# Whole-unit hi/lo weight splitting for the expert stream, with recounted ready semaphores

A Trainium2 kernel in raw Bass, reviewed for correctness before it was run.

## The reference

~~~python
import math
import jax, jax.numpy as jnp
from jax import lax
import numpy as np
D_MODEL = 2048
BATCH = 1
SEQ = 256
DEPTH = 2
N_A_LAYERS = DEPTH // 2
N_B_LAYERS = DEPTH - N_A_LAYERS
BLOCK_Q = 128
EPS = 1e-6
SB_HEADS = 16
SB_HEAD_DIM = D_MODEL // SB_HEADS
MLA_HEADS = 16
QK_NOPE = 128
QK_ROPE = 64
V_HEAD = 128
Q_LORA = 512
KV_LORA = 512
ROPE_BASE = 10000.0
PEER_HEADS = 8
N_KEYS = 128
N_EXPERTS = N_KEYS * N_KEYS
PEER_TOPK = 16
PEER_KEY_DIM = 256
PEER_HALF = PEER_KEY_DIM // 2
PEER_CHUNK = 128
kernel_name = 'hybrid_yoco_stickbreak_mla_peer'
def rmsnorm(x, g):
    xf = x.astype(jnp.float32)
    y = xf * lax.rsqrt(jnp.mean(xf * xf, axis=-1, keepdims=True) + EPS)
    return (y * g.astype(jnp.float32)).astype(x.dtype)
def rope(x, positions):
    r = x.shape[-1]
    inv_freq = ROPE_BASE ** (-jnp.arange(0, r, 2, dtype=jnp.float32) / r)
    ang = positions.astype(jnp.float32)[..., None] * inv_freq
    cos = jnp.cos(ang)[:, :, None, :]
    sin = jnp.sin(ang)[:, :, None, :]
    xf = x.astype(jnp.float32)
    x1, x2 = xf[..., : r // 2], xf[..., r // 2:]
    out = jnp.concatenate([x1 * cos - x2 * sin, x2 * cos + x1 * sin], axis=-1)
    return out.astype(x.dtype)
def stick_breaking_attention(h, w_qkv, w_o):
    b, s, _ = h.shape
    q, k, v = jnp.split(h @ w_qkv, 3, axis=-1)
    q = q.reshape(b, s, SB_HEADS, SB_HEAD_DIM)
    k = k.reshape(b, s, SB_HEADS, SB_HEAD_DIM)
    v = v.reshape(b, s, SB_HEADS, SB_HEAD_DIM)
    scale = SB_HEAD_DIM ** -0.5
    outs = []
    for i in range(s // BLOCK_Q):
        lo, hi = i * BLOCK_Q, (i + 1) * BLOCK_Q
        z = jnp.einsum('bqhd,bkhd->bhqk', q[:, lo:hi], k[:, :hi]).astype(jnp.float32) * scale
        causal = jnp.arange(hi)[None, :] < jnp.arange(lo, hi)[:, None]
        log_1m_beta = jnp.where(causal, jax.nn.log_sigmoid(-z), 0.0)
        tail = lax.cumsum(log_1m_beta, axis=3, reverse=True) - log_1m_beta
        a = jnp.where(causal, jnp.exp(jax.nn.log_sigmoid(z) + tail), 0.0)
        outs.append(jnp.einsum('bhqk,bkhd->bqhd', a.astype(v.dtype), v[:, :hi]))
    o = jnp.concatenate(outs, axis=1).reshape(b, s, SB_HEADS * SB_HEAD_DIM)
    return o @ w_o
def mla_shared_kv(x, positions, kv_norm_g, w_dkv, kv_latent_g, w_ukv):
    b, s, _ = x.shape
    h = rmsnorm(x, kv_norm_g)
    ckv = h @ w_dkv
    c = rmsnorm(ckv[..., :KV_LORA], kv_latent_g)
    k_rope = rope(ckv[..., None, KV_LORA:], positions)[:, :, 0, :]
    kv = (c @ w_ukv).reshape(b, s, MLA_HEADS, QK_NOPE + V_HEAD)
    return kv[..., :QK_NOPE], k_rope, kv[..., QK_NOPE:]
def mla_attention(h, positions, k_nope, k_rope, v, w_dq, q_latent_g, w_uq, w_o):
    b, s, _ = h.shape
    cq = rmsnorm(h @ w_dq, q_latent_g)
    q = (cq @ w_uq).reshape(b, s, MLA_HEADS, QK_NOPE + QK_ROPE)
    q_nope = q[..., :QK_NOPE]
    q_rope = rope(q[..., QK_NOPE:], positions)
    scale = (QK_NOPE + QK_ROPE) ** -0.5
    outs = []
    for i in range(s // BLOCK_Q):
        lo, hi = i * BLOCK_Q, (i + 1) * BLOCK_Q
        sc = (jnp.einsum('bqhd,bkhd->bhqk', q_nope[:, lo:hi], k_nope[:, :hi])
              + jnp.einsum('bqhr,bkr->bhqk', q_rope[:, lo:hi], k_rope[:, :hi])).astype(jnp.float32) * scale
        causal = jnp.arange(hi)[None, :] <= jnp.arange(lo, hi)[:, None]
        p = jax.nn.softmax(jnp.where(causal, sc, -jnp.inf), axis=-1)
        outs.append(jnp.einsum('bhqk,bkhd->bqhd', p.astype(v.dtype), v[:, :hi]))
    o = jnp.concatenate(outs, axis=1).reshape(b, s, MLA_HEADS * V_HEAD)
    return o @ w_o
def peer_ffn(h, w_q, keys_1, keys_2, expert_u, expert_v):
    b, s, d = h.shape
    q = (h @ w_q).reshape(b, s, PEER_HEADS, 2, PEER_HALF)
    s1 = jnp.einsum('bshd,hkd->bshk', q[..., 0, :], keys_1).astype(jnp.float32)
    s2 = jnp.einsum('bshd,hkd->bshk', q[..., 1, :], keys_2).astype(jnp.float32)
    v1, i1 = lax.top_k(s1, PEER_TOPK)
    v2, i2 = lax.top_k(s2, PEER_TOPK)
    cand_sc = (v1[..., :, None] + v2[..., None, :]).reshape(b, s, PEER_HEADS, PEER_TOPK * PEER_TOPK)
    cand_id = (i1[..., :, None] * N_KEYS + i2[..., None, :]).reshape(b, s, PEER_HEADS, PEER_TOPK * PEER_TOPK)
    top_sc, pos = lax.top_k(cand_sc, PEER_TOPK)
    ids = jnp.take_along_axis(cand_id, pos, axis=-1)
    g = jax.nn.softmax(top_sc, axis=-1).astype(h.dtype)
    n_sel = PEER_HEADS * PEER_TOPK
    n_chunks = (b * s) // PEER_CHUNK
    hc = h.reshape(n_chunks, PEER_CHUNK, d)
    idc = ids.reshape(n_chunks, PEER_CHUNK, n_sel)
    gc = g.reshape(n_chunks, PEER_CHUNK, n_sel)
    def chunk_fn(args):
        hx, idx, gx = args
        u = jnp.take(expert_u, idx, axis=0)
        act = jax.nn.gelu(jnp.einsum('ced,cd->ce', u, hx), approximate=False)
        vv = jnp.take(expert_v, idx, axis=0)
        return jnp.einsum('ce,ced->cd', gx * act, vv)
    out = lax.map(chunk_fn, (hc, idc, gc))
    return out.reshape(b, s, d)
def setup_inputs(seed: int = 0) -> dict:
    key = jax.random.key(seed)
    ks = jax.random.split(key, 24)
    def nrm(k, shape, scale):
        return jax.random.normal(k, shape, jnp.float32) * scale
    def gain(k, shape):
        return 1.0 + 0.01 * jax.random.normal(k, shape, jnp.float32)
    x = jax.random.normal(ks[0], (BATCH, SEQ, D_MODEL), jnp.float32)
    offsets = jax.random.randint(ks[1], (BATCH, 1), 0, 1024, dtype=jnp.int32)
    positions = (jnp.arange(SEQ, dtype=jnp.int32)[None, :] + offsets).astype(jnp.int32)
    return {
        'x': x,
        'positions': positions,
        'sb_norm_g': gain(ks[2], (N_A_LAYERS, D_MODEL)),
        'sb_w_qkv': nrm(ks[3], (N_A_LAYERS, D_MODEL, 3 * SB_HEADS * SB_HEAD_DIM), D_MODEL ** -0.5),
        'sb_w_o': nrm(ks[4], (N_A_LAYERS, SB_HEADS * SB_HEAD_DIM, D_MODEL), (SB_HEADS * SB_HEAD_DIM) ** -0.5),
        'kv_norm_g': gain(ks[5], (D_MODEL,)),
        'mla_w_dkv': nrm(ks[6], (D_MODEL, KV_LORA + QK_ROPE), D_MODEL ** -0.5),
        'mla_kv_latent_g': gain(ks[7], (KV_LORA,)),
        'mla_w_ukv': nrm(ks[8], (KV_LORA, MLA_HEADS * (QK_NOPE + V_HEAD)), KV_LORA ** -0.5),
        'mla_norm_g': gain(ks[9], (N_B_LAYERS, D_MODEL)),
        'mla_w_dq': nrm(ks[10], (N_B_LAYERS, D_MODEL, Q_LORA), D_MODEL ** -0.5),
        'mla_q_latent_g': gain(ks[11], (N_B_LAYERS, Q_LORA)),
        'mla_w_uq': nrm(ks[12], (N_B_LAYERS, Q_LORA, MLA_HEADS * (QK_NOPE + QK_ROPE)), Q_LORA ** -0.5),
        'mla_w_o': nrm(ks[13], (N_B_LAYERS, MLA_HEADS * V_HEAD, D_MODEL), (MLA_HEADS * V_HEAD) ** -0.5),
        'peer_norm_g': gain(ks[14], (DEPTH, D_MODEL)),
        'peer_w_q': nrm(ks[15], (DEPTH, D_MODEL, PEER_HEADS * PEER_KEY_DIM), D_MODEL ** -0.5),
        'peer_keys_1': nrm(ks[16], (DEPTH, PEER_HEADS, N_KEYS, PEER_HALF), PEER_HALF ** -0.5),
        'peer_keys_2': nrm(ks[17], (DEPTH, PEER_HEADS, N_KEYS, PEER_HALF), PEER_HALF ** -0.5),
        'peer_u': nrm(ks[18], (DEPTH, N_EXPERTS, D_MODEL), D_MODEL ** -0.5),
        'peer_v': nrm(ks[19], (DEPTH, N_EXPERTS, D_MODEL), PEER_HEADS ** -0.5),
        'final_norm_g': gain(ks[20], (D_MODEL,)),
    }
def reference(x, positions, sb_norm_g, sb_w_qkv, sb_w_o, kv_norm_g, mla_w_dkv, mla_kv_latent_g,
              mla_w_ukv, mla_norm_g, mla_w_dq, mla_q_latent_g, mla_w_uq, mla_w_o, peer_norm_g,
              peer_w_q, peer_keys_1, peer_keys_2, peer_u, peer_v, final_norm_g):
    k_nope = k_rope = v_shared = None
    for layer in range(DEPTH):
        if layer < N_A_LAYERS:
            x = x + stick_breaking_attention(rmsnorm(x, sb_norm_g[layer]), sb_w_qkv[layer], sb_w_o[layer])
        else:
            if layer == N_A_LAYERS:
                k_nope, k_rope, v_shared = mla_shared_kv(x, positions, kv_norm_g, mla_w_dkv,
                                                         mla_kv_latent_g, mla_w_ukv)
            j = layer - N_A_LAYERS
            x = x + mla_attention(rmsnorm(x, mla_norm_g[j]), positions, k_nope, k_rope, v_shared,
                                  mla_w_dq[j], mla_q_latent_g[j], mla_w_uq[j], mla_w_o[j])
        x = x + peer_ffn(rmsnorm(x, peer_norm_g[layer]), peer_w_q[layer], peer_keys_1[layer],
                         peer_keys_2[layer], peer_u[layer], peer_v[layer])
    return rmsnorm(x, final_norm_g)
_drawn_inputs = setup_inputs
def setup_inputs(seed=0):
    import zlib
    import numpy as np
    out = dict(_drawn_inputs(seed))
    spreads = {}
    factors = {'kv_norm_g': 7.324,
     'mla_kv_latent_g': 7.757,
     'mla_norm_g': 8.0,
     'mla_q_latent_g': 8.0,
     'final_norm_g': 5.738}
    for name, (base, spread) in spreads.items():
        noise = np.random.default_rng([zlib.crc32(name.encode()), seed]).standard_normal(out[name].shape)
        drawn = base * np.exp(spread * noise) if base else spread * noise
        out[name] = __import__('jax').numpy.asarray(drawn.astype(out[name].dtype))
    for name, factor in factors.items():
        out[name] = (out[name] * factor).astype(out[name].dtype)
    return out
~~~

## The kernel before

This version passed the check below.

Parts that the change does not touch are left out, as marked.

~~~python
from contextlib import ExitStack
import numpy as np
import concourse.bass as bass
from concourse import mybir
F32 = mybir.dt.float32
F32R = mybir.dt.float32r
U32 = mybir.dt.uint32
I32 = mybir.dt.int32
F16 = mybir.dt.float16
BF16 = mybir.dt.bfloat16
ALU = mybir.AluOpType
ACT = mybir.ActivationFunctionType
AX = mybir.AxisListType
P = 128
D = 2048
S = 256
NC_TOK = S // P
KT = D // P
HEADS = 16
LORA = 512
LT = LORA // P
ROPE = 64
HALF_ROPE = ROPE // 2
PEER_HEADS = 8
TOPK = 16
NKEYS = 128
EPS = 1e-6
UNIT = 2048
HALF = UNIT // 2
RAW_SLOTS = 4
HALF_SLOTS = 4
LEAD = 2
TILES = NKEYS
GROUP = 4
GROUPS = TILES // GROUP
QUARTERS = D // 512
LINE = 512
STAGED = 2 * GROUP
ROUTE_AT = 2
DECODE_AT = ROUTE_AT + 3 * 8
SCATTER_AT = 26
ZERO_STORES = NKEYS // GROUP
EXP_TILE = 12
SP_LEAD = 6
FINAL_PIECES = 4
STEPS = HEADS + 3
ML_SLOTS = 20
ML_LAG = 2
ML_TURNED = 8
ML_OUTS = {9: (0, 1), 10: (2, 3), 11: (4, 5), 12: (6, 7), 13: (8, 9), 15: (10, 11), 17: (12, 13), 18: (14,), 19: (15,)}
WEIGHT_SLOTS = 5
UNSCALED = 6
ANGLES_AT = 10
XT_PIECES = 4
SB_SCALE = 128 ** -0.5
MLA_SCALE = (128 + ROPE) ** -0.5
NEG = -1e30
N_CONSTS = 10
TWO_PI_PARTS = (6.28125, 0.0019350051879882812, 3.0199159795074593e-07)
PI_BELOW = 3.1415925
ROUND = 1.5 * 2.0 ** 23
PHASE_UNITS = [("qk", 32), ("v", 16), ("wo", 16), ("wq0", 16), ("peer0", 2 * TILES),
               ("c", 4), ("rope", 1), ("dq", 4), ("kn", 4), ("uqr", 2), ("uqn", 4), ("mv", 4),
               ("mwo", 16), ("wq1", 16), ("peer1", 2 * TILES)]
PHASE_A = [("qk", 32), ("stick", 16), ("wq0", 16), ("peer0", TILES), ("kr", 1), ("ct", 2),
           ("kn", 8), ("uqn", 8), ("wq1", 16), ("peer1", TILES)]
PHASE_B = [("v", 4), ("wo", 4), ("c", 1), ("dq", 1), ("uqr", 2), ("mv", 4), ("mwo", 4)]
PHASE_C = [("inv_sb", 1), ("stick", 16), ("rows_p0", 8), ("inv_p0", 1), ("wq0", 16), ("rows_kv", 8),
# ... lines 69 to 81 left out
G_LKV = 5 * KT
G_LQ = G_LKV + LT
N_GAINS = G_LQ + LT
# ... lines 85 to 121 left out
class Steps:
    def __init__(self, engine, semaphore):
        self.engine, self.semaphore, self.count = engine, semaphore, 0
    def do(self, instruction):
        instruction.then_inc(self.semaphore, 1)
        self.count += 1
    def sync(self):
        self.engine.wait_ge(self.semaphore, self.count)
def build_program(nc, x, x_t, positions, stream, keys, gains, final_g, inv_freq, out):
    with ExitStack() as ctx:
        def sem(name):
            return ctx.enter_context(nc.semaphore(name))
        def sb(name, shape, dt=F32):
            return ctx.enter_context(nc.sbuf_tensor(name, shape, dt))
# ... lines 136 to 154 left out
        KB = 1024
# ... lines 156 to 170 left out
        LIVE = 3 * P
# ... lines 172 to 222 left out
        bank = [ctx.enter_context(nc.psum_tensor(f"bank{i}", [P, 512], F32)) for i in range(8)]
# ... lines 224 to 230 left out
        w_dram = [nc.dram_tensor(f"w_rows{k}", (NKEYS, P, S), F32, kind="Internal").ap() for k in range(2)]
        a_dram = [nc.dram_tensor(f"act_rows{k}", (GROUPS, P, GROUP * S), F32, kind="Internal").ap() for k in range(2)]
# ... lines 233 to 294 left out
        GRANTED = 2
        def halves(n0):
            for j in range(2):
                h = 2 * n0 + j
                yield j, h % HALF_SLOTS, h // HALF_SLOTS
        def gpsimd_takes(n0, s):
            if weight_gains(n0) is not None:
                return False
            if any(U0[f"peer{k}"] + SCATTER_AT <= n0 < U0[f"peer{k}"] + TILES for k in range(2)):
                return False
            if U0["kn"] + 2 <= n0 < U0["mwo"]:
                return s % 2 == 1
            busy = any(U0[f"wq{k}"] + LEAD <= n0 < U0[f"peer{k}"] + SCATTER_AT for k in range(2))
            return s % 2 == 1 if busy else s == HALF_SLOTS - 1
        def unit_done(engine, n0):
            *_, (_, s, k) = halves(n0)
            engine.wait_ge(used[s], k + 1)
        block = ctx.enter_context(nc.Block())
        @block.sync
        def _(sp):
            sp.dma_start(gain_t[:], gains).then_inc(gains_in, 16)
            def load_xt(i):
                kts = slice(i * KT // XT_PIECES, (i + 1) * KT // XT_PIECES)
                sp.dma_start(xt_in[:, kts, :], x_t[:, kts, :]).then_inc(xt_landed[i], 16)
            def load(n0):
                if n0 >= RAW_SLOTS:
                    for j, s, k in halves(n0 - RAW_SLOTS):
                        sp.wait_ge(lo_ready[s], k + 1)
                slot = n0 % RAW_SLOTS
                sp.dma_start(raw[:, slot, :], stream[n0]).then_inc(raw_in[slot], 16)
            load_xt(0)
            load(0)
            for i in range(1, XT_PIECES):
                load_xt(i)
            load(1)
            for c in range(NC_TOK):
                sp.dma_start(x_res[:, c, :], x[c * P:(c + 1) * P, :]).then_inc(x_in[c], 16)
                load(2 + c)
            sp.dma_start(pos_i[:], positions).then_inc(boot, 16)
            sp.dma_start(invf[:], inv_freq.to_broadcast([P, HALF_ROPE])).then_inc(boot, 16)
            def store_zeros(k, g):
                if g == 0:
                    sp.wait_ge(zeros_set, k + 1)
                sp.dma_start(w_dram[k][GROUP * g:GROUP * (g + 1)].rearrange("h p t -> p h t"), zeros[k][:]).then_inc(
                    zeroed[k], 16)
            for n in range(2 + NC_TOK, N_UNITS):
                load(n)
                k, some = zero_store(n)
                for g in some:
                    store_zeros(k, g)
            for i in range(FINAL_PIECES):
                c, at = final_piece(i)
                sp.wait_ge(final_ready, i + 1)
                sp.dma_start(out[c * P:(c + 1) * P, at], xn[:, c, at]).then_inc(stored, 16)
            sp.wait_ge(stored, 16 * FINAL_PIECES)
        @block.gpsimd
        def _(pool):
            pool.memset(ident[:], 0.0).then_inc(consts, 1)
            pool.memset(neg_upper[:], 0.0).then_inc(consts, 1)
            pool.memset(ones[:], 1.0).then_inc(consts, 1)
            pool.memset(not_below[:], 0.0).then_inc(consts, 1)
            pool.wait_ge(consts, 4)
            pool.affine_select(out=ident[:], in_=ident[:], compare_op=ALU.not_equal, fill=1.0, base=0,
                               pattern=[[-1, P]], channel_multiplier=1).then_inc(consts, 1)
            pool.wait_ge(consts, 5)
            pool.affine_select(out=neg_upper[:], in_=neg_upper[:], compare_op=ALU.is_ge, fill=NEG, base=0,
                               pattern=[[-1, P]], channel_multiplier=1).then_inc(consts, 1)
            for b in (0, 2):
                pool.affine_select(out=not_below[:, b, :], in_=not_below[:, b, :], compare_op=ALU.is_gt, fill=NEG,
                                   base=0, pattern=[[-1, P]], channel_multiplier=1).then_inc(consts, 1)
            pool.tensor_copy(ident_b[:], ident[:]).then_inc(consts, 1)
            pool.iota(token[:], pattern=[[P, NC_TOK]], base=0, channel_multiplier=1,
                      allow_small_or_imprecise_dtypes=True).then_inc(consts, 1)
            pool.memset(zeros[0][:], 0.0).then_inc(zeros_set, 1)
            def split_lo(n0):
                for j, s, k in halves(n0):
                    if gpsimd_takes(n0, s) and n0 < N_UNITS:
                        pool.wait_ge(hi_ready[s], k + 1)
                        pool.tensor_tensor(lo[:, s, :], raw[:, n0 % RAW_SLOTS, j * HALF:(j + 1) * HALF],
                                           hi[:, s, :].bitcast(F32), ALU.subtract).then_inc(lo_ready[s], 1)
            def split_range(first, last):
                for n in range(first, last):
                    split_lo(n)
            def scatter(layer):
                pool.wait_ge(zeroed[layer], 16 * ZERO_STORES)
                pool.wait_ge(sel_ready, layer + 1)
                rows = w_dram[layer].rearrange("i p t -> (i p t)").unsqueeze(1)
                for h in range(PEER_HEADS):
                    if h >= 1:
                        pool.wait_ge(scattered[h - 1], 16 * NC_TOK * TOPK * (layer + 1))
                    for c in range(NC_TOK):
                        for k in range(TOPK * h, TOPK * (h + 1)):
                            pool.indirect_dma_start(
                                rows, bass.IndirectOffsetOnAxis(ap=place_u[:, c, k:k + 1], axis=0), gate[:, c, k:k + 1],
                                None, compute_op=ALU.add).then_inc(scattered[h], 16)
            split_range(0, U0["peer0"] + 4)
            pool.wait_ge(stds, 2)
            pool.memset(zeros[1][:], 0.0).then_inc(zeros_set, 1)
            split_range(U0["peer0"] + 4, U0["peer0"] + SCATTER_AT)
            scatter(0)
            split_range(U0["peer0"] + SCATTER_AT, U0["peer1"] + SCATTER_AT)
            scatter(1)
            split_range(U0["peer1"] + SCATTER_AT, N_UNITS)
        @block.scalar
        def _(act):
            steps = Steps(act, act_step)
            def split_hi(n0, parts=(0, 1)):
                if n0 >= N_UNITS:
                    return
                slot = n0 % RAW_SLOTS
                act.wait_ge(raw_in[slot], 16 * (n0 // RAW_SLOTS + 1))
                if n0 == U0["rope"]:
                    act.wait_ge(rope_scaled, 1)
                for j, s, k in halves(n0):
                    if j not in parts:
                        continue
                    if k > 0:
                        act.wait_ge(used[s], k)
                    half = raw[:, slot, j * HALF:(j + 1) * HALF]
                    pieces = gain_pieces(n0, j)
                    if pieces is None:
                        act.activation(hi[:, s, :], half, ACT.Copy).then_inc(hi_ready[s], 1)
                    else:
                        for col, at in pieces:
                            ins = act.activation(hi[:, s, at], half[:, at], ACT.Copy, scale=gain_t[:, col:col + 1])
                        ins.then_inc(hi_ready[s], 1)
            def split_range(first, last):
                for n in range(first, last):
# ... lines 423 to 436 left out
            def rows_hi(phase, f, col):
                idx = C0[phase] + f
                act.wait_ge(c_full, idx + 1)
                if col is None:
                    act.activation(act_t[:, 2 * f:2 * f + 2, 0, :], ps_c[idx % 2][:].rearrange("p (k t) -> p k t", k=2),
                                   ACT.Copy).then_inc(gain_hi, 1)
                    return
                for k in range(2):
# ... lines 445 to 456 left out
            def copy_heads(dst, h, idx, n, j):
                (_, s, k) = list(halves(n))[j]
                act.wait_ge(used[s], k + 1)
                act.activation(dst[:, h:h + 2, :].rearrange("p h t -> p (h t)"), ps_a[idx % 2][:],
                               ACT.Copy).then_inc(a_free, 1)
            def square_block(q):
                for c in range(NC_TOK):
# ... lines 464 to 499 left out
            def load_group(layer, g):
# ... lines 501 to 507 left out
                act.dma_start(w_part[g % 2][:], w_dram[layer][GROUP * g:GROUP * (g + 1)].rearrange(
                    "h p t -> p h t")).then_inc(aw_in[g % 2], 16)
            def peer(layer):
                base, out0 = U0[f"peer{layer}"], U0[f"peer{layer}"] + TILES
                a0 = A0[f"peer{layer}"]
# ... lines 513 to 516 left out
                def coefficients_hi(g):
                    act.wait_ge(weighted, layer * GROUPS + g + 1)
                    if g >= 2:
                        unit_done(act, out0 + GROUP * (g - 1) - 1)
                    act.activation(wa[g % 2][:, :, 0, :], acts[g % 2][:], ACT.Copy).then_inc(wa_hi, 1)
                act.preload_act_table_set("gelu_and_others")
                for j in range(TILES):
# ... lines 524 to 581 left out
            def head_hi(h):
                act.wait_ge(o_full, h + 1)
                act.activation(ot_t[:, 0, h, :], ps_head[:, 0:S], ACT.Copy).then_inc(ot_hi, 1)
            for i in range(STEPS):
                n = U0["v"] + i + LEAD
# ... lines 587 to 607 left out
                if 2 <= i <= HEADS + 1:
                    g = i - 2
                    act.wait_ge(c_full, C0["stick"] + g + 1)
                    if g >= WEIGHT_SLOTS:
                        act.wait_ge(o_full, g - WEIGHT_SLOTS + 1)
                    act.activation(st_w[:, g % WEIGHT_SLOTS, :], ps_sums[:, 0:LIVE], ACT.Copy).then_inc(c_free, 1)
                split_hi(n, parts=(1,))
            output_product("wo", "rows_p0", G_P0, begun=STEPS - HEADS)
# ... lines 616 to 664 left out
            def latent_hi(h):
                act.wait_ge(mo_full, h + 1)
                act.activation(ot_t[:, 0, h, :], ps_a[h % 2][:, 0:S], ACT.Copy).then_inc(mo_hi, 1)
            for s in range(ML_SLOTS):
                n, j = slot_unit(s)
                outs = ML_OUTS.get(s, ())
                nb = n - U0["mv"]
                if s == ML_LAG:
                    for f in range(4):
                        act.wait_ge(qr_full, f + 1)
                        act.activation(qr_t[:, 2 * f:2 * f + 2, :].rearrange("p h t -> p (h t)"), ps_rope[f][:],
                                       ACT.Copy).then_inc(qr_copied, 1)
                if j == 0 and 1 <= nb <= 4:
                    unit_done(act, n - 1)
                    act.activation(mv_tok[:, 1, 512 * (nb - 1):512 * nb], ps_b[0][1][:], ACT.Copy).then_inc(mv_half, 1)
                for h in outs[0:1]:
                    latent_hi(h)
# ... lines 682 to 694 left out
                if h is not None:
# ... lines 696 to 698 left out
                    act.activation(ml_pt[:, h % ML_TURNED, :], ps_turned[h % 2][:, 0:LIVE],
                                   ACT.Copy).then_inc(ml_copied, 1)
                if n < U0["mv"]:
                    q = n - U0["uqn"]
# ... lines 703 to 705 left out
            routing(1)
            peer(1)
            for c in range(NC_TOK):
                for q in range(QUARTERS):
                    at = slice(512 * q, 512 * (q + 1))
                    act.wait_ge(v_added, 2 * QUARTERS + c * QUARTERS + q + 1)
                    steps.do(act.activation(xn[:, c, at], x_res[:, c, at], ACT.Square,
                                            accum_out=square_parts[:, c, q:q + 1]))
                steps.sync()
                steps.do(act.activation(act_t[:, 0, 0, 0:QUARTERS], square_parts[:, c, :], ACT.Copy,
                                        accum_out=stat[:, c:c + 1]))
                steps.sync()
                act.activation(stat[:, c:c + 1], stat[:, c:c + 1], ACT.Sqrt, bias=eps_t[:, 0:1],
                               scale=1.0 / D).then_inc(stds, 1)
        @block.vector
        def _(dve):
            steps = Steps(dve, dve_step)
            def split_lo(n0, parts=(0, 1)):
                for j, s, k in halves(n0):
                    if not gpsimd_takes(n0, s) and n0 < N_UNITS and j in parts:
                        dve.wait_ge(hi_ready[s], k + 1)
                        half = raw[:, n0 % RAW_SLOTS, j * HALF:(j + 1) * HALF]
                        pieces = gain_pieces(n0, j)
                        if pieces is None:
                            dve.tensor_tensor(lo[:, s, :], half, hi[:, s, :].bitcast(F32),
                                              ALU.subtract).then_inc(lo_ready[s], 1)
                        else:
                            for col, at in pieces:
                                ins = dve.scalar_tensor_tensor(
                                    out=lo[:, s, at], in0=half[:, at], scalar=gain_t[:, col:col + 1],
                                    in1=hi[:, s, at].bitcast(F32), op0=ALU.mult, op1=ALU.subtract)
                            ins.then_inc(lo_ready[s], 1)
            def sum_halves(dst, idx):
                dve.tensor_reduce(dst, ps_a[idx % 2][:].rearrange("p (w t) -> p t w", w=2), AX.X,
# ... lines 740 to 774 left out
            def rows_lo(phase, f, col):
# ... lines 776 to 778 left out
                if col is None:
                    dve.tensor_tensor(act_t[:, 2 * f:2 * f + 2, 1, :],
                                      ps_c[idx % 2][:].rearrange("p (k t) -> p k t", k=2),
                                      act_t[:, 2 * f:2 * f + 2, 0, :].bitcast(F32), ALU.subtract).then_inc(c_free, 1)
                    return
                for k in range(2):
# ... lines 785 to 897 left out
            def start_decoding(layer):
# ... lines 899 to 902 left out
                dve.tensor_tensor(e, rows, rows[:, :, 0:1].to_broadcast([P, NC_TOK * PEER_HEADS, TOPK]),
                                  ALU.subtract).then_inc(soft_in, 1)
                flat = sel_p[:].rearrange("p c h k -> p (c h k)")
                steps.do(dve.tensor_scalar(pos_u[:, 0, :], flat, 4, None, ALU.logical_shift_right))
# ... lines 907 to 912 left out
                steps.sync()
            def decode(w, k0, k_end):
                steps.sync()
                for k in range(k0, k_end):
# ... lines 917 to 942 left out
            def route_step(layer, i):
# ... lines 944 to 958 left out
                elif n == 13:
                    finish_softmax(layer)
            def peer(layer):
                base, out0 = U0[f"peer{layer}"], U0[f"peer{layer}"] + TILES
                a0 = A0[f"peer{layer}"]
# ... lines 964 to 966 left out
                def coefficients_lo(g):
                    dve.wait_ge(wa_hi, layer * GROUPS + g + 1)
                    dve.tensor_tensor(wa[g % 2][:, :, 1, :], acts[g % 2][:], wa[g % 2][:, :, 0, :].bitcast(F32),
                                      ALU.subtract).then_inc(wa_lo, 1)
                def sum_tile(t):
                    unit_done(dve, base + t)
# ... lines 973 to 1001 left out
            def add_columns(q):
                if q % 2 == 0:
                    dve.wait_ge(cols_done, q // 2 + 1)
                else:
                    _, s, k = list(halves(U0["peer0"] + 2 * TILES - 1))[q // 2]
                    dve.wait_ge(used[s], k + 1)
                for c in range(NC_TOK):
                    r = x_res[:, c, 512 * q:512 * (q + 1)]
# ... lines 1010 to 1076 left out
            def head_lo(h):
                dve.wait_ge(ot_hi, h + 1)
                dve.tensor_tensor(ot_t[:, 1, h, :], ps_head[:, 0:S], ot_t[:, 0, h, :].bitcast(F32),
                                  ALU.subtract).then_inc(o_free, 1)
            for i in range(STEPS):
                n = U0["v"] + i
# ... lines 1083 to 1101 left out
                if i < HEADS:
# ... lines 1103 to 1109 left out
                    dve.wait_ge(st_soft, i + 1)
                    dve.tensor_tensor(arg, arg, sp_, ALU.subtract).then_inc(st_args, 1)
                split_lo(n + LEAD, parts=(1,))
            output_product("wo", "rows_p0", G_P0, begun=STEPS - HEADS)
            routing(0)
            peer(0)
            def scale_rope():
                slot = U0["rope"] % RAW_SLOTS
                dve.wait_ge(raw_in[slot], 16 * (U0["rope"] // RAW_SLOTS + 1))
                w_rope = raw[:, slot, 0:KT * ROPE].rearrange("p (k f) -> p k f", f=ROPE)
                dve.tensor_tensor(w_rope, w_rope, gain_t[:, G_KV:G_KV + KT].unsqueeze(2).to_broadcast([P, KT, ROPE]),
# ... lines 1121 to 1191 left out
            def latent_lo(h):
                dve.wait_ge(mo_hi, h + 1)
                dve.tensor_tensor(ot_t[:, 1, h, :], ps_a[h % 2][:, 0:S], ot_t[:, 0, h, :].bitcast(F32),
                                  ALU.subtract).then_inc(mo_free, 1)
            for s in range(ML_SLOTS):
                n, j = slot_unit(s)
# ... lines 1198 to 1223 left out
            routing(1)
            peer(1)
            dve.wait_ge(gain_row_in, 16)
            for i in range(FINAL_PIECES):
                c, at = final_piece(i)
                if i % (FINAL_PIECES // NC_TOK) == 0:
                    dve.wait_ge(stds, 7 + c)
                    steps.do(dve.reciprocal(stat[:, 2 + c:3 + c], stat[:, c:c + 1]))
                    steps.sync()
                dve.scalar_tensor_tensor(out=xn[:, c, at], in0=x_res[:, c, at], scalar=stat[:, 2 + c:3 + c],
                                         in1=gain_row[:, at], op0=ALU.mult, op1=ALU.mult).then_inc(final_ready, 1)
        @block.tensor
        def _(pe):
            mm = pe.matmul
            def feature_half(n0, j, ps, high_first, rows=None):
                _, s, k = list(halves(n0))[j]
                for run, high in enumerate((high_first, not high_first)):
                    pe.wait_ge((hi_ready if high else lo_ready)[s], k + 1)
                    for q in range(KT // 2):
                        kt = KT // 2 * j + q
                        if rows is not None and run == 0 and kt % 2 == 0:
                            pe.wait_ge(rows[0], rows[1] + kt // 2 + 1)
                        at = slice(q * P, (q + 1) * P)
                        if high:
                            ins = mm(ps[:], hi[:, s, at], act_t[:, kt, :, :].rearrange("p w t -> p (w t)"),
                                     start=(kt == 0), stop=(kt == KT - 1), skip_group_check=True)
                        else:
                            ins = mm(ps[:, 0:S], lo[:, s, at], act_t[:, kt, 0, :], start=False, stop=False,
                                     skip_group_check=True)
                ins.then_inc(used[s], 1)
            def weights_by_features(n0, ps, middle=None, rows=None):
                for j in range(2):
                    if j and middle:
                        middle()
                    feature_half(n0, j, ps, j == 0, rows)
            def unit_a(n0, idx, middle=None, rows=None):
                pe.wait_ge(a_free, idx + 1)
                weights_by_features(n0, ps_a[idx % 2], middle, rows)
            def tokens_by_columns(n0, pair, act, kt0, kt_end, width=512, k_tiles=2, middle=None):
                for j, s, k in halves(n0):
                    pe.wait_ge(lo_ready[s], k + 1)
                    if middle:
                        middle(j)
                    for q in range(k_tiles):
                        kt = kt0 + k_tiles * j + q
                        w_hi, w_lo = (t[:, s, q * width:(q + 1) * width] for t in (hi, lo))
                        for c in range(NC_TOK):
                            a_hi, a_lo = (act(kt, w, c) for w in range(2))
                            o = pair[c][:, 0:width]
                            mm(o, a_hi, w_hi, start=(kt == 0), stop=False)
                            mm(o, a_hi, w_lo, start=False, stop=False)
                            ins = mm(o, a_lo, w_hi, start=False, stop=(kt == kt_end - 1))
                    ins.then_inc(used[s], 1)
            def block_b(n0, idx, act, n_units, middle=lambda u, j: None):
                pe.wait_ge(b_free, idx + 1)
                for u in range(n_units):
                    tokens_by_columns(n0 + u, ps_b[idx % 2], act, 4 * u, 4 * n_units, middle=lambda j: middle(u, j))
            def turn(blocks_, first, banks, freed, full):
                for f in range((len(blocks_) + 3) // 4):
                    idx = first + f
                    pe.wait_ge(freed, idx + 1)
                    for q, blk in enumerate(blocks_[4 * f:4 * f + 4]):
                        ins = pe.transpose(banks[idx % 2][:, q * P:(q + 1) * P], blk, ident[:])
                    ins.then_inc(full, 1)
# ... lines 1288 to 1300 left out
            def turn_block(phase, b_phase, q):
                pe.wait_ge(b_free, GRANTED + B0[b_phase] + q + 1)
                turn_x(phase, 2 * q)
                turn_x(phase, 2 * q + 1)
            def spread_inverse(phase, count):
                idx = C0[phase]
                pe.wait_ge(c_free, idx + 1)
                pe.wait_ge(inv_diag_ready, count)
                for c in range(NC_TOK):
                    ins = mm(ps_c[idx % 2][:, c * P:(c + 1) * P], ones[:], inv_diag[:, c, :], start=True, stop=True)
                ins.then_inc(c_full, 1)
            def output_product(phase, rows_phase, first_block=lambda u, j: None):
                for q in range(QUARTERS):
                    def middle(u, j):
                        if q == 0:
                            first_block(u, j)
                        elif u == 0 and j == 1:
                            turn_block(rows_phase, phase, q - 1)
                    block_b(U0[phase] + 4 * q, B0[phase] + q, by_head, 4, middle)
            def head_products(n0, a0, act, middle=lambda j: None):
                for j, s, k in halves(n0):
                    pe.wait_ge(lo_ready[s], k + 1)
                    middle(j)
                    idx = a0 + j
                    pe.wait_ge(a_free, idx + 1)
                    for m in range(2):
                        o = ps_a[idx % 2][:, m * S:(m + 1) * S]
                        for kt in range(LT):
                            at = (LT * m + kt) * P
                            w_hi, w_lo = hi[:, s, at:at + P], lo[:, s, at:at + P]
                            mm(o, w_hi, act[:, kt, 0, :], start=(kt == 0), stop=False)
                            mm(o, w_hi, act[:, kt, 1, :], start=False, stop=False)
                            ins = mm(o, w_lo, act[:, kt, 0, :], start=False, stop=(kt == LT - 1))
                    ins.then_inc(used[s], 1)
            def head_outputs(ps, full, h, v, w):
                v0, v1 = (v[:, c, h * P:(h + 1) * P] for c in range(NC_TOK))
# ... lines 1337 to 1351 left out
            def routing(layer):
                rows_phase, b_phase = f"rows_p{layer}", "mwo" if layer else "wo"
                n0, a0 = U0[f"wq{layer}"], A0[f"wq{layer}"]
                for j in range(2):
                    for i in range(2):
                        if j == 0:
                            pe.wait_ge(a_free, a0 + i + 1)
                        feature_half(n0 + i, j, ps_a[(a0 + i) % 2], i == 0,
                                     (c_free, GRANTED + C0[rows_phase]) if i == 0 else None)
                        if (i, j) == (0, 0):
                            turn_block(rows_phase, b_phase, QUARTERS - 1)
                spread_inverse(f"inv_p{layer}", 2 + layer)
                for i in range(2, 2 * PEER_HEADS):
                    u = key_unit(i)
                    middle = (lambda u=u: keys_product(layer, u)) if u is not None else None
                    unit_a(n0 + i, a0 + i, middle=middle)
            def turn_kv(f):
                pe.wait_ge(v_added, 2 * (f // 2 + 1))
                if f == 1:
                    pe.wait_ge(v_added, 2 * NC_TOK)
                turn_x("rows_kv", f)
            def last_columns(out0):
                tiles = (TILES - 2, TILES - 1)
                for q in range(QUARTERS):
                    j, at = q // 2, slice(512 * (q % 2), 512 * (q % 2 + 1))
                    for t in tiles:
                        g, i = divmod(t, GROUP)
                        _, s, k = list(halves(out0 + t))[j]
                        pe.wait_ge(lo_ready[s], k + 1)
                        for c in range(NC_TOK):
                            a_hi, a_lo = (wa[g % 2][:, i, w, c * P:(c + 1) * P] for w in range(2))
                            o = ps_out[c][q][:]
                            mm(o, a_hi, hi[:, s, at], start=False, stop=False)
                            mm(o, a_hi, lo[:, s, at], start=False, stop=False)
                            ins = mm(o, a_lo, hi[:, s, at], start=False, stop=(t == TILES - 1))
                        if q % 2 == 1:
                            ins.then_inc(used[s], 1)
                        elif t == TILES - 1:
                            ins.then_inc(cols_done, 1)
                        if (q, t) == (QUARTERS - 1, TILES - 2):
                            turn_kv(3)
                    if q == 1:
                        turn_kv(0)
                    elif q == 2:
                        turn_kv(1)
                        turn_kv(2)
            def peer(layer):
                base, out0 = U0[f"peer{layer}"], U0[f"peer{layer}"] + TILES
                a0 = A0[f"peer{layer}"]
                def out_unit(t):
                    g, i = divmod(t, GROUP)
                    if i == 0:
                        pe.wait_ge(wa_lo, layer * GROUPS + g + 1)
                    first, last = t == 0, t == TILES - 1
                    for j, s, k in halves(out0 + t):
                        pe.wait_ge(lo_ready[s], k + 1)
                        for c in range(NC_TOK):
                            if t == 0 and j == 1 and c == 0:
                                pe.wait_ge(a_free, GRANTED + a0 + TILES)
                            a_hi, a_lo = (wa[g % 2][:, i, w, c * P:(c + 1) * P] for w in range(2))
                            cols = [(ps_out[c][2 * j + q], slice(512 * q, 512 * (q + 1))) for q in range(2)]
                            for o, at in cols:
                                mm(o[:], a_hi, hi[:, s, at], start=first, stop=False)
                            for o, at in cols:
                                mm(o[:], a_hi, lo[:, s, at], start=False, stop=False)
                            for o, at in cols:
                                ins = mm(o[:], a_lo, hi[:, s, at], start=False, stop=last)
                        ins.then_inc(used[s], 1)
                for j in range(TILES):
                    u, middle = key_unit(2 * PEER_HEADS + j), None
                    if u is not None:
                        middle = lambda u=u: keys_product(layer, u)
                    unit_a(base + j, a0 + j, middle=middle)
                pe.wait_ge(c_free, GRANTED + C0[f"wq{layer}"] + 2 * PEER_HEADS)
                def last_unit():
                    t = TILES - 1
                    g, i = divmod(t, GROUP)
                    for j, s, k in halves(out0 + t):
                        pe.wait_ge(lo_ready[s], k + 1)
                    for c in range(NC_TOK):
                        a_hi, a_lo = (wa[g % 2][:, i, w, c * P:(c + 1) * P] for w in range(2))
                        for j, s, k in halves(out0 + t):
                            cols = [(ps_out[c][2 * j + q], slice(512 * q, 512 * (q + 1))) for q in range(2)]
                            for o, at in cols:
                                mm(o[:], a_hi, hi[:, s, at], start=False, stop=False)
                            for o, at in cols:
                                mm(o[:], a_hi, lo[:, s, at], start=False, stop=False)
                            for o, at in cols:
                                ins = mm(o[:], a_lo, hi[:, s, at], start=False, stop=True)
                        ins.then_inc(rows_done, 1)
                if layer == 0:
                    for t in range(TILES - 2):
                        out_unit(t)
                    last_columns(out0)
                    return
                for t in range(TILES - 1):
# ... lines 1448 to 1497 left out
            routing(0)
            peer(0)
            def kv_rows(u, j):
                f = 2 * u + j
                if f + 4 < KT // 2:
                    turn_kv(f + 4)
                pe.wait_ge(c_free, GRANTED + C0["rows_kv"] + f + 1)
            block_b(U0["c"], B0["c"], by_k_tile(act_t), 4, kv_rows)
            n, idx = U0["rope"], A0["kr"]
            (_, s0, k0), (_, s1, k1) = halves(n)
            ps = ps_a[idx % 2]
            pe.wait_ge(a_free, idx + 1)
            pe.wait_ge(lo_ready[s0], k0 + 1)
            for kt in range(KT):
                w_hi, w_lo = (t[:, s0, kt * ROPE:(kt + 1) * ROPE] for t in (hi, lo))
                first, last = kt == 0, kt == KT - 1
                mm(ps[0:ROPE, :], w_hi, act_t[:, kt, :, :].rearrange("p w t -> p (w t)"), start=first, stop=False,
                   skip_group_check=True)
                ins = mm(ps[0:ROPE, 0:S], w_lo, act_t[:, kt, 0, :], start=False, stop=last, skip_group_check=True)
            ins.then_inc(used[s0], 1)
            pe.wait_ge(used[s0], k0 + 1)
            pe.wait_ge(lo_ready[s1], k1 + 1)
            pe.sem_inc(used[s1], 1)
            def turn_rope():
                idx = C0["krk"]
                pe.wait_ge(c_free, idx + 1)
                pe.wait_ge(a_free, GRANTED + A0["kr"] + 1)
                for c in range(NC_TOK):
                    ins = pe.transpose(ps_c[idx % 2][:, c * ROPE:(c + 1) * ROPE], kr_raw[:, c * P:(c + 1) * P],
                                       ident[0:ROPE, 0:ROPE])
                ins.then_inc(c_full, 1)
            def latent_rows(u, j):
                if (u, j) == (2, 0):
                    pe.wait_ge(xn_ready, 1)
# ... lines 1532 to 1628 left out
def kernel(**inputs):
# ... lines 1630 to 1666 left out
    aps = {k[3:]: nc.dram_tensor(k, v.shape, mybir.dt.from_np(v.dtype), kind="ExternalInput").ap()
           for k, v in arrays.items()}
    out = nc.dram_tensor("out", (S, D), F32, kind="ExternalOutput").ap()
# ... lines 1670 to 1673 left out
~~~

## The change

The streamed weight units are split into a rounded `hi` part and a residual `lo` part, so far one 1024-column half at a time. For the PEER expert units the change lets ScalarE round both halves in one 2048-column activation. Where GpSimd takes neither half, VectorE likewise subtracts both in one instruction, which saves per-instruction cost. A wide instruction raises only the first half's semaphore, so `tally` computes for every unit and half which semaphore to wait on and to what count, and every waiter goes through `hi_of` or `lo_of`.

~~~diff
--- before.py
+++ after.py
@@ -305,8 +305,28 @@
             if U0["kn"] + 2 <= n0 < U0["mwo"]:
                 return s % 2 == 1
             busy = any(U0[f"wq{k}"] + LEAD <= n0 < U0[f"peer{k}"] + SCATTER_AT for k in range(2))
             return s % 2 == 1 if busy else s == HALF_SLOTS - 1
+        def expert_unit(n0):
+            return any(U0[f"peer{k}"] + LEAD <= n0 < U0[f"peer{k}"] + 2 * TILES - LEAD for k in range(2))
+        def whole_lo(n0):
+            return expert_unit(n0) and not any(gpsimd_takes(n0, s) for _, s, _ in halves(n0))
+        def tally(whole):
+            counts, of = [0] * HALF_SLOTS, {}
+            for n in range(N_UNITS):
+                (_, s0, _), (_, s1, _) = halves(n)
+                for s in ((s0,) if whole(n) else (s0, s1)):
+                    counts[s] += 1
+                for j, s in enumerate((s0, s0 if whole(n) else s1)):
+                    of[n, j] = s, counts[s]
+            return of
+        hi_count, lo_count = tally(expert_unit), tally(whole_lo)
+        def hi_of(n0, j):
+            s, count = hi_count[n0, j]
+            return hi_ready[s], count
+        def lo_of(n0, j):
+            s, count = lo_count[n0, j]
+            return lo_ready[s], count
         def unit_done(engine, n0):
             *_, (_, s, k) = halves(n0)
             engine.wait_ge(used[s], k + 1)
         block = ctx.enter_context(nc.Block())
@@ -318,9 +338,9 @@
                 sp.dma_start(xt_in[:, kts, :], x_t[:, kts, :]).then_inc(xt_landed[i], 16)
             def load(n0):
                 if n0 >= RAW_SLOTS:
                     for j, s, k in halves(n0 - RAW_SLOTS):
-                        sp.wait_ge(lo_ready[s], k + 1)
+                        sp.wait_ge(*lo_of(n0 - RAW_SLOTS, j))
                 slot = n0 % RAW_SLOTS
                 sp.dma_start(raw[:, slot, :], stream[n0]).then_inc(raw_in[slot], 16)
             load_xt(0)
             load(0)
@@ -368,9 +388,9 @@
             pool.memset(zeros[0][:], 0.0).then_inc(zeros_set, 1)
             def split_lo(n0):
                 for j, s, k in halves(n0):
                     if gpsimd_takes(n0, s) and n0 < N_UNITS:
-                        pool.wait_ge(hi_ready[s], k + 1)
+                        pool.wait_ge(*hi_of(n0, j))
                         pool.tensor_tensor(lo[:, s, :], raw[:, n0 % RAW_SLOTS, j * HALF:(j + 1) * HALF],
                                            hi[:, s, :].bitcast(F32), ALU.subtract).then_inc(lo_ready[s], 1)
             def split_range(first, last):
                 for n in range(first, last):
@@ -404,8 +424,15 @@
                 slot = n0 % RAW_SLOTS
                 act.wait_ge(raw_in[slot], 16 * (n0 // RAW_SLOTS + 1))
                 if n0 == U0["rope"]:
                     act.wait_ge(rope_scaled, 1)
+                if expert_unit(n0):
+                    (_, s0, k), (_, s1, _) = halves(n0)
+                    act.wait_ge(used[s0], k)
+                    act.wait_ge(used[s1], k)
+                    act.activation(hi[:, s0:s1 + 1, :].rearrange("p s f -> p (s f)"), raw[:, slot, :],
+                                   ACT.Copy).then_inc(hi_ready[s0], 1)
+                    return
                 for j, s, k in halves(n0):
                     if j not in parts:
                         continue
                     if k > 0:
@@ -720,11 +747,18 @@
         @block.vector
         def _(dve):
             steps = Steps(dve, dve_step)
             def split_lo(n0, parts=(0, 1)):
+                if whole_lo(n0):
+                    (_, s0, _), (_, s1, _) = halves(n0)
+                    dve.wait_ge(*hi_of(n0, 0))
+                    dve.tensor_tensor(lo[:, s0:s1 + 1, :].rearrange("p s f -> p (s f)"), raw[:, n0 % RAW_SLOTS, :],
+                                      hi[:, s0:s1 + 1, :].rearrange("p s f -> p (s f)").bitcast(F32),
+                                      ALU.subtract).then_inc(lo_ready[s0], 1)
+                    return
                 for j, s, k in halves(n0):
                     if not gpsimd_takes(n0, s) and n0 < N_UNITS and j in parts:
-                        dve.wait_ge(hi_ready[s], k + 1)
+                        dve.wait_ge(*hi_of(n0, j))
                         half = raw[:, n0 % RAW_SLOTS, j * HALF:(j + 1) * HALF]
                         pieces = gain_pieces(n0, j)
                         if pieces is None:
                             dve.tensor_tensor(lo[:, s, :], half, hi[:, s, :].bitcast(F32),
@@ -1237,9 +1271,9 @@
             mm = pe.matmul
             def feature_half(n0, j, ps, high_first, rows=None):
                 _, s, k = list(halves(n0))[j]
                 for run, high in enumerate((high_first, not high_first)):
-                    pe.wait_ge((hi_ready if high else lo_ready)[s], k + 1)
+                    pe.wait_ge(*(hi_of if high else lo_of)(n0, j))
                     for q in range(KT // 2):
                         kt = KT // 2 * j + q
                         if rows is not None and run == 0 and kt % 2 == 0:
                             pe.wait_ge(rows[0], rows[1] + kt // 2 + 1)
@@ -1260,9 +1294,9 @@
                 pe.wait_ge(a_free, idx + 1)
                 weights_by_features(n0, ps_a[idx % 2], middle, rows)
             def tokens_by_columns(n0, pair, act, kt0, kt_end, width=512, k_tiles=2, middle=None):
                 for j, s, k in halves(n0):
-                    pe.wait_ge(lo_ready[s], k + 1)
+                    pe.wait_ge(*lo_of(n0, j))
                     if middle:
                         middle(j)
                     for q in range(k_tiles):
                         kt = kt0 + k_tiles * j + q
@@ -1318,9 +1352,9 @@
                             turn_block(rows_phase, phase, q - 1)
                     block_b(U0[phase] + 4 * q, B0[phase] + q, by_head, 4, middle)
             def head_products(n0, a0, act, middle=lambda j: None):
                 for j, s, k in halves(n0):
-                    pe.wait_ge(lo_ready[s], k + 1)
+                    pe.wait_ge(*lo_of(n0, j))
                     middle(j)
                     idx = a0 + j
                     pe.wait_ge(a_free, idx + 1)
                     for m in range(2):
@@ -1376,9 +1410,9 @@
                     j, at = q // 2, slice(512 * (q % 2), 512 * (q % 2 + 1))
                     for t in tiles:
                         g, i = divmod(t, GROUP)
                         _, s, k = list(halves(out0 + t))[j]
-                        pe.wait_ge(lo_ready[s], k + 1)
+                        pe.wait_ge(*lo_of(out0 + t, j))
                         for c in range(NC_TOK):
                             a_hi, a_lo = (wa[g % 2][:, i, w, c * P:(c + 1) * P] for w in range(2))
                             o = ps_out[c][q][:]
                             mm(o, a_hi, hi[:, s, at], start=False, stop=False)
@@ -1403,9 +1437,9 @@
                     if i == 0:
                         pe.wait_ge(wa_lo, layer * GROUPS + g + 1)
                     first, last = t == 0, t == TILES - 1
                     for j, s, k in halves(out0 + t):
-                        pe.wait_ge(lo_ready[s], k + 1)
+                        pe.wait_ge(*lo_of(out0 + t, j))
                         for c in range(NC_TOK):
                             if t == 0 and j == 1 and c == 0:
                                 pe.wait_ge(a_free, GRANTED + a0 + TILES)
                             a_hi, a_lo = (wa[g % 2][:, i, w, c * P:(c + 1) * P] for w in range(2))
@@ -1426,9 +1460,9 @@
                 def last_unit():
                     t = TILES - 1
                     g, i = divmod(t, GROUP)
                     for j, s, k in halves(out0 + t):
-                        pe.wait_ge(lo_ready[s], k + 1)
+                        pe.wait_ge(*lo_of(out0 + t, j))
                     for c in range(NC_TOK):
                         a_hi, a_lo = (wa[g % 2][:, i, w, c * P:(c + 1) * P] for w in range(2))
                         for j, s, k in halves(out0 + t):
                             cols = [(ps_out[c][2 * j + q], slice(512 * q, 512 * (q + 1))) for q in range(2)]
@@ -1506,18 +1540,18 @@
             n, idx = U0["rope"], A0["kr"]
             (_, s0, k0), (_, s1, k1) = halves(n)
             ps = ps_a[idx % 2]
             pe.wait_ge(a_free, idx + 1)
-            pe.wait_ge(lo_ready[s0], k0 + 1)
+            pe.wait_ge(*lo_of(n, 0))
             for kt in range(KT):
                 w_hi, w_lo = (t[:, s0, kt * ROPE:(kt + 1) * ROPE] for t in (hi, lo))
                 first, last = kt == 0, kt == KT - 1
                 mm(ps[0:ROPE, :], w_hi, act_t[:, kt, :, :].rearrange("p w t -> p (w t)"), start=first, stop=False,
                    skip_group_check=True)
                 ins = mm(ps[0:ROPE, 0:S], w_lo, act_t[:, kt, 0, :], start=False, stop=last, skip_group_check=True)
             ins.then_inc(used[s0], 1)
             pe.wait_ge(used[s0], k0 + 1)
-            pe.wait_ge(lo_ready[s1], k1 + 1)
+            pe.wait_ge(*lo_of(n, 1))
             pe.sem_inc(used[s1], 1)
             def turn_rope():
                 idx = C0["krk"]
                 pe.wait_ge(c_free, idx + 1)
~~~

## The check

The check is the build for the chip, then a run in the instruction-level simulator with its race detector on. The run must end, and the outputs must be finite and agree with the reference within bounds. The ways it can end:

A. it passes
B. a data race: two accesses to the same memory (SBUF, PSUM or DRAM) that nothing orders, a PSUM bank conflict among them
C. a semaphore race: a wait that different increments can meet, or an increment or clear that is not ordered with a wait and can change what the wait sees
D. deadlock or hang: instructions wait on each other for ever, whether the build finds the cycle, the simulator stops, or the run times out
E. NaN or inf turns up in an output or on the way
F. wrong values: finite, but they differ from the reference by more than the check allows
G. a read of memory that was never written or still holds another tile's data, or an access out of bounds
H. the build refuses the kernel: no space, an operand or instruction that the hardware rules do not allow, or a check of the builder such as low-precision accumulation
I. the chip stops the program with an error

## The review, before the run

**Unit map.** The phases give peer0 = 80, c = 336, rope = 340, wq1 = 375, peer1 = 391 and `N_UNITS` = 647. A unit uses slots (0,1) if even and (2,3) if odd, and both halves have k = n//2. So `(_, s0, k), (_, s1, _) = halves(n0)` is sound, and `s0:s1 + 1` is always two adjacent slots.

**Increment counts.** Expert units of layer 0 are 82..333.
- hi: all 252 units raise only `hi_ready[0]` or `hi_ready[2]`. After unit 335, `hi_ready[1]` and `hi_ready[3]` stand at 168 − 126 = 42.
- lo: GpSimd takes the odd slot in 82..105, nothing in 106..207, and slot 3 in 208..333. Whole units are therefore 106..207 and the even ones of 208..333.
- That leaves `lo_ready[1]` at 168 − 114 = 54 and `lo_ready[3]` at 168 − 51 = 117. `tally` uses the same predicates, so unit 336 waits for 55 on `lo_ready[1]`.
- A leftover `k + 1` wait on an odd slot would ask for 169 and hang. Every visible wait is converted: `load`, both `split_lo`, `feature_half`, `tokens_by_columns`, `head_products`, `last_columns`, `out_unit`, `last_unit` and rope.

**Who raises what.** Slots 0 and 2 of `lo_ready` belong to VectorE alone. Slots 1 and 3 mix VectorE and GpSimd. Each new increment follows `hi_ready`, which follows `used`, which follows the PE's wait on the previous increment. The increments stay ordered, so no semaphore race is seen.

**Reuse of hi and lo.** The wide activation waits `used[s0]` and `used[s1]` at k, so PE has finished both halves of unit n−2. PE waited for `lo` before that, so the lo engine's read of `hi` is over too. The `lo` writers wait for `hi_of`, which carries the same order.

**Reuse of raw.** `load` waits for both halves' `lo_of`, and each lo writer waited for the activation that also reads `raw`. A GpSimd half correctly waits on `hi_ready[s0]`.

**Boundaries.** The last two peer units go by halves, which suits the column-first order of `last_columns`. `last_unit` of layer 1 reads a non-expert unit. For n ≥ `N_UNITS`, `expert_unit` is false and the range test precedes the table lookup.

**Shapes and numerics.** Source and destination are both 2048 contiguous fp32-sized elements, and the bitcast follows a mergeable rearrange. The arithmetic per element is unchanged. Expert weights appear to carry no gains, because the peer gain is applied to the rows through `G_P0`. Ignoring `gain_pieces` is then right.

**New blocking edge, the least trusted place.** In 82..105 GpSimd owns the odd half. VectorE used to need only `hi` of half 0, hence only PE's first half of unit n−2. Now `dve.wait_ge(*hi_of(n0, 0))` needs PE's whole unit n−2, including its `middle`, a `keys_product` in the first few peer units.

If a VectorE step that this product waits for came after `split_lo(n)` in its program, the engines would deadlock. ScalarE already blocked on `used[s1]` there, so its share must come earlier, and VectorE's loop most likely mirrors it. A product lagging its own wq unit by two or more, with the VectorE steps it waits for done at least one iteration earlier, stays safe.

In 208..333 the odd units have the same edge. In layer 0 the PE wait for `a_free` between halves sits only in unit 208, and its successor in the slot, 210, is an even unit that VectorE already did in full. In 106..207 VectorE already needed both halves.

**Second doubt.** The wide branches ignore `parts`, so a call pair by parts on an expert unit would run twice. The visible `parts` calls are in the stick loop, units 34..52, well outside.

A 0.70, B 0.03, C 0.03, D 0.17, E 0.01, F 0.03, G 0.01, H 0.02, I 0.00
Forecast: A.

## The result

The version passed the check. It also gave the right result on a Trainium2 chip.

## Which parts matter

Each of these was run through the same check:

- the change without its part at lines 372 to 408 (from `pool.wait_ge(hi_ready[s], k + 1)`) of the kernel before: failed with a data race ("RaceCondition: Single-core race (core 0) / WRITE(lo) without proper synchronization with prior op READ(lo) which is PE instruction #3285, but this WRITE is only synchronized with PE instructions through #3284. / Prior Instruction I-17720 :  PE Matmult wait:S[lo_ready1]>=53 out=[dt.float32@bank0_set:[[512, 128], [1, 256]]] in=[dt.float32r@act_t_set+4096:[[8192, 128], [1, 256]], dt.float32r@lo_set+1024:[[4096, 128], [1, 128]]] start_tensor_calc=False stop_tensor_calc=False tile_size=(128, 128) tile_position=(0, 0) ")
- the change without its part at lines 724 to 1241 (from `for j, s, k in halves(n0):`) of the kernel before: deadlocked ("DeadlockException: Deadlock detected! / simulate(): machine quiescent with 38 timeline(s) still parked — deadlock: /   core 0 I-17051: parked on DeviceAcquire { device: Engine { engine: PE, component: WAIT_STAGE }, role: OTHER, parts: DeviceParts { mask: 65535, mode: 0 } }")
- the change without its part at lines 1430 to 1519 (from `pe.wait_ge(lo_ready[s], k + 1)`) of the kernel before: deadlocked ("DeadlockException: Deadlock detected! / simulate(): machine quiescent with 31 timeline(s) still parked — deadlock: /   core 0 I-11173: parked on SemWait { wait: SyncWait { sync_type: semaphore, id: 118, ant_name: Some("hi_ready1"), wait_mode: sem_ge_imm, wait_value: Some(46), wait_reg: None }, receive_overhead_ns: 7 }")

## Why

**Counts on the odd slots.** A wide instruction raises only `s0`, so `hi_ready[1]`, `hi_ready[3]` and parts of `lo_ready[1]` and `lo_ready[3]` fall behind the old `k + 1` rule. `tally` recounts them with the same predicates that choose the wide path, and every waiter shown takes its number from `hi_of` or `lo_of`.

Two runs with parts left out show what stale waits cost.

- **Lines 1430 to 1519 left out** (the waits in `last_unit` and the rope product). Rope is unit 340, with slots 0 and 1 and k = 170. Its second wait would ask `lo_ready[1]` for 171, while the tally reaches 171 − 114 = 57.
  - PE stops there, before `pe.sem_inc(used[s1], 1)` in its program. For unit 342 ScalarE needs `used[1]` at 171 before it can round half 1, so that half's `lo` writer waits on `hi_ready[1]`.
  - By the tally, units 0..80 give 41, and units 334, 336, 338, 340 and 342 give 42 to 46. The tool names `hi_ready1` with `wait_value: Some(46)`, which is unit 342.
  - The wait in `last_unit` (unit 646, asking 324) has the same flaw, but it lies later and was not run alone.
- **Lines 724 to 1241 left out** (VectorE's split and the wait in `feature_half`). By count, PE sticks in unit 82. The second run of its half 1 would ask `hi_ready[1]` for 42, and the wide activation leaves it at 41 until unit 334. The message shows only an instruction waiting for PE's wait stage, so the unit is inferred.

**Reuse of `lo`.** The wide subtraction writes both slots after one wait, `dve.wait_ge(*hi_of(n0, 0))`. That is enough only because the activation behind it first passes `act.wait_ge(used[s0], k)` and `act.wait_ge(used[s1], k)`.

The run without lines 372 to 408 decides this point, since ScalarE then works by halves again. `hi_ready[s0]` then comes after `used[s0]` alone, and VectorE may overwrite slot s1 while PE still reads it.

- The tool reports a write to `lo` against a PE read at `lo_set+1024`, which is slot 1, by a matmul that waited for `lo_ready1` at 53.
- Even units 0..104 all raise `lo_ready[1]`, because GpSimd takes slot 1 in 82..104. So 53 is unit 104, and the writer fits unit 106, the first whole unit.
- That run also restored GpSimd's old wait. That wait agrees with the half-wise counts and does not explain the race.

**Reuse of `hi` and `raw`.** The two `used` waits also cover `hi`, since PE waits for the `lo` halves before it raises `used`. `load` waits on `lo_of` for both halves, and each `lo` writer waits for the activation that reads `raw`. GpSimd's half in 82..105 waits on `hi_ready[s0]`, the only one the wide activation raises.

**Numerics and shapes.** Each wide instruction covers 2048 columns, two adjacent slots of `hi` or `lo` and one slot of `raw`, and the arithmetic per element is unchanged. The wide branch skips `gain_pieces`. The outputs agree with the reference within the check's bounds, which fits expert units carrying no gains.

**New blocking edge.** In 82..105 VectorE's half 0 now needs PE to have finished all of unit n−2. The check passed, so this closes no cycle. The VectorE lines that would show why are not printed, so the reason is not established.

**Not settled.** The two-unit margins of `expert_unit` were not varied (not run). Whether the change saves time is not shown either.

## On a chip

The simulator pass alone leaves real timing open; the stated run on a Trainium2 chip gave the right result but reports no speed. By the Trainium skill's SBUF page, a VectorE instruction with two SBUF inputs and a GpSimd instruction that reads SBUF block each other for a whole instruction, so the wider subtraction can hold GpSimd longer. What that costs was not measured here.

## The review in hindsight

The forecast was right, and the deciding step was the recount: "That leaves `lo_ready[1]` at 168 − 114 = 54 and `lo_ready[3]` at 168 − 51 = 117", followed by the check that every visible wait had been converted. The runs fit the numbers for slot 1; none of the messages shows the 117. The race report's `lo_ready1` at 53 is unit 104, one short of the review's 54 after unit 335, and `hi_ready1` at 46 is four even units past its 42.

The review also named the right guard for reuse, "The wide activation waits `used[s0]` and `used[s1]` at k", and the run without the wide activation raced on exactly that.

The largest doubt, the new blocking edge in 82..105, was real as an added dependency and rested on VectorE lines that are left out. The review gave deadlock as a whole 0.17, and the pass settles that it closes no cycle. There is no real flaw to name.

## What to carry to other kernels

When two instructions are merged and only one of two semaphores is raised, recount every later wait on the quiet one, far past the changed region: by the count, a rope wait outside the expert units was enough to hang this kernel. Derive the counts from the same predicate that picks the merged path. Check too that the merged producer takes over the waits of both halves, because consumers that now wait on one semaphore rely on it for the order of both buffers.
